# New DRAM layout for the mixed activations, and reordered preparation of the combined output weights in the output projection

A Trainium2 kernel in Tile, reviewed for correctness before it was run.

## The reference

~~~python
import math
import jax, jax.numpy as jnp
from jax import lax
import numpy as np
D_MODEL = 1024
BATCH = 1
SEQ = 2048
DEPTH = 1
GRID_W = 64
MIX_WIDTH = 2 * D_MODEL
HG_WIDTH = MIX_WIDTH // 2
HG_HEAD_DIM = 128
HG_HEADS = HG_WIDTH // HG_HEAD_DIM
HG_CHUNK = 32
NA_WIDTH = MIX_WIDTH - HG_WIDTH
NA_HEAD_DIM = 64
NA_HEADS = NA_WIDTH // NA_HEAD_DIM
NA_ROWS_MAX = 8
NA_KC = 16
NA_SPAN = 2 * NA_KC
IN_COLS = 5 * HG_WIDTH + 4 * NA_WIDTH
ADA_COLS = 3 * D_MODEL
DEEPNORM_ALPHA = (2 * DEPTH) ** 0.25
DEEPNORM_BETA = (8 * DEPTH) ** -0.25
LN_EPS = 1e-5
RMS_EPS = 1e-6
kernel_name = "hymba_hgrn2_natten_deepnorm_encoder"
def _layernorm(x):
    xf = x.astype(jnp.float32)
    mu = jnp.mean(xf, axis=-1, keepdims=True)
    var = jnp.mean(jnp.square(xf - mu), axis=-1, keepdims=True)
    return (xf - mu) * lax.rsqrt(var + LN_EPS)
def _rmsnorm(x, g):
    xf = x.astype(jnp.float32)
    return xf * lax.rsqrt(jnp.mean(jnp.square(xf), axis=-1, keepdims=True) + RMS_EPS) * g.astype(jnp.float32)
def _hgrn2_lower_bounds(lb_logits):
    p = jax.nn.softmax(lb_logits.astype(jnp.float32), axis=0)
    cs = jnp.cumsum(p, axis=0)
    return cs - cs[0:1]
def _hgrn2_chunk_scan(q, k, v, log_f):
    B, H, S, DK = q.shape
    DV = v.shape[-1]
    C = HG_CHUNK
    N = S // C
    q, k, log_f = (t.reshape(B, H, N, C, DK) for t in (q, k, log_f))
    v = v.reshape(B, H, N, C, DV)
    b = jnp.cumsum(log_f, axis=3)
    b_mid = b[:, :, :, C // 2 - 1:C // 2]
    b_last = b[:, :, :, C - 1:]
    scores = jnp.einsum('bhntd,bhnsd->bhnts', q * jnp.exp(b - b_mid), k * jnp.exp(b_mid - b))
    lower_tri = jnp.tril(jnp.ones((C, C), dtype=bool))
    scores = jnp.where(lower_tri, scores, 0.0)
    o_intra = jnp.einsum('bhnts,bhnsv->bhntv', scores, v)
    q_inter = q * jnp.exp(b)
    k_end = k * jnp.exp(b_last - b)
    decay = jnp.exp(b_last[:, :, :, 0])
    def step(state, xs):
        qc, kc, vc, dc = xs
        o = jnp.einsum('bhtd,bhdv->bhtv', qc, state)
        state = dc[..., None] * state + jnp.einsum('bhtd,bhtv->bhdv', kc, vc)
        return state, o
    xs = tuple(jnp.moveaxis(t, 2, 0) for t in (q_inter, k_end, v, decay))
    _, o_inter = lax.scan(step, jnp.zeros((B, H, DK, DV), q.dtype), xs)
    o = o_intra + jnp.moveaxis(o_inter, 0, 2)
    return o.reshape(B, H, S, DV)
def _hgrn2_branch(q_in, i_in, zf_fw, zf_bw, g_in, lb_fw, lb_bw, norm_g):
    B, S, _ = q_in.shape
    def heads(t):
        return t.astype(jnp.float32).reshape(B, S, HG_HEADS, HG_HEAD_DIM).transpose(0, 2, 1, 3)
    q = heads(q_in)
    v = heads(i_in)
    def direction(z, lb, flip):
        f = heads(lb + (1.0 - lb) * jax.nn.sigmoid(z.astype(jnp.float32)))
        qq, vv = q, v
        if flip:
            f, qq, vv = (jnp.flip(t, axis=2) for t in (f, q, v))
        o = _hgrn2_chunk_scan(qq, 1.0 - f, vv, jnp.log(f))
        return jnp.flip(o, axis=2) if flip else o
    o = direction(zf_fw, lb_fw, False) + direction(zf_bw, lb_bw, True)
    o = _rmsnorm(o.transpose(0, 2, 1, 3), norm_g).reshape(B, S, HG_WIDTH)
    return o.astype(g_in.dtype) * jax.nn.silu(g_in)
def _neighbourhood_attention(q, k, v, rpb):
    B, H, R, W, dh = q.shape
    KR = min(NA_ROWS_MAX, R)
    nqb = W // NA_KC
    qc = jnp.arange(W)
    cs = jnp.clip(qc - NA_KC // 2, 0, W - NA_KC)
    ks = jnp.minimum(cs[::NA_KC], W - NA_SPAN)
    key_cols = ks[:, None] + jnp.arange(NA_SPAN)
    qcols = qc.reshape(nqb, NA_KC)
    cs_b = cs.reshape(nqb, NA_KC)
    kc3 = key_cols[:, None, :]
    col_mask = (kc3 >= cs_b[:, :, None]) & (kc3 < cs_b[:, :, None] + NA_KC)
    col_off = jnp.clip(kc3 - qcols[:, :, None] + NA_KC - 1, 0, 2 * NA_KC - 2)
    col_bias = rpb.astype(jnp.float32)[:, :, col_off]
    scale = NA_HEAD_DIM ** -0.5
    def one_row(r):
        rs = jnp.clip(r - KR // 2, 0, R - KR)
        k_rows = lax.dynamic_slice_in_dim(k, rs, KR, axis=2)
        v_rows = lax.dynamic_slice_in_dim(v, rs, KR, axis=2)
        k_blk = jnp.take(k_rows, key_cols, axis=3)
        v_blk = jnp.take(v_rows, key_cols, axis=3)
        q_row = lax.dynamic_index_in_dim(q, r, axis=2, keepdims=False).reshape(B, H, nqb, NA_KC, dh)
        s = jnp.einsum('bhjqd,bhrjcd->bhjqrc', q_row, k_blk).astype(jnp.float32) * scale
        row_off = rs + jnp.arange(KR) - r + NA_ROWS_MAX - 1
        bias = jnp.take(col_bias, row_off, axis=1).transpose(0, 2, 3, 1, 4)
        s = jnp.where(col_mask[:, :, None, :], s + bias[None], -jnp.inf)
        p = jax.nn.softmax(s.reshape(B, H, nqb, NA_KC, KR * NA_SPAN), axis=-1)
        p = p.reshape(B, H, nqb, NA_KC, KR, NA_SPAN).astype(v.dtype)
        o = jnp.einsum('bhjqrc,bhrjcd->bhjqd', p, v_blk)
        return o.reshape(B, H, W, dh)
    return lax.map(one_row, jnp.arange(R))
def setup_inputs(seed: int = 0) -> dict:
    key = jax.random.key(seed)
    ks = jax.random.split(key, 12)
    f32 = jnp.float32
    x = jax.random.normal(ks[0], (BATCH, SEQ, D_MODEL), f32)
    c = jax.random.normal(ks[1], (BATCH, D_MODEL), f32)
    ada_w = jax.random.normal(ks[2], (DEPTH, D_MODEL, ADA_COLS), f32) * D_MODEL ** -0.5
    ada_b = jax.random.normal(ks[3], (DEPTH, ADA_COLS), f32) * 0.02
    w_in = jax.random.normal(ks[4], (DEPTH, D_MODEL, IN_COLS), f32) * D_MODEL ** -0.5
    lb_logits = jax.random.normal(ks[5], (2, DEPTH, HG_WIDTH), f32)
    hg_norm_g = 1.0 + 0.02 * jax.random.normal(ks[6], (DEPTH, HG_HEAD_DIM), f32)
    rpb = jax.random.normal(ks[7], (DEPTH, NA_HEADS, 2 * NA_ROWS_MAX - 1, 2 * NA_KC - 1), f32) * 0.1
    w_out = jax.random.normal(ks[8], (DEPTH, MIX_WIDTH, D_MODEL), f32) * (MIX_WIDTH ** -0.5 * DEEPNORM_BETA)
    ln_g = 1.0 + 0.02 * jax.random.normal(ks[9], (DEPTH, D_MODEL), f32)
    ln_b = 0.02 * jax.random.normal(ks[10], (DEPTH, D_MODEL), f32)
    return {"x": x, "c": c, "ada_w": ada_w, "ada_b": ada_b, "w_in": w_in, "lb_logits": lb_logits,
            "hg_norm_g": hg_norm_g, "rpb": rpb, "w_out": w_out, "ln_g": ln_g, "ln_b": ln_b}
def reference(x, c, ada_w, ada_b, w_in, lb_logits, hg_norm_g, rpb, w_out, ln_g, ln_b):
    B, S, D = x.shape
    R = S // GRID_W
    lb_fw_all = _hgrn2_lower_bounds(lb_logits[0])
    lb_bw_all = _hgrn2_lower_bounds(lb_logits[1])
    c_act = jax.nn.silu(c)
    split_pts = np.cumsum([HG_WIDTH] * 5 + [NA_WIDTH] * 3).tolist()
    def na_heads(t):
        return t.reshape(B, R, GRID_W, NA_HEADS, NA_HEAD_DIM).transpose(0, 3, 1, 2, 4)
    for l in range(DEPTH):
        mod = c_act @ ada_w[l] + ada_b[l]
        shift, scale, gate = jnp.split(mod, 3, axis=-1)
        h = (_layernorm(x) * (1.0 + scale[:, None, :]) + shift[:, None, :]).astype(x.dtype)
        proj = h @ w_in[l]
        q_h, i_h, zf_fw, zf_bw, g_h, q_n, k_n, v_n, g_n = jnp.split(proj, split_pts, axis=-1)
        y_hg = _hgrn2_branch(q_h, i_h, zf_fw, zf_bw, g_h, lb_fw_all[l], lb_bw_all[l], hg_norm_g[l])
        o_na = _neighbourhood_attention(na_heads(q_n), na_heads(k_n), na_heads(v_n), rpb[l])
        o_na = o_na.transpose(1, 0, 3, 2, 4).reshape(B, S, NA_WIDTH)
        y_na = o_na * jax.nn.silu(g_n)
        y = jnp.concatenate([y_hg, y_na], axis=-1) @ w_out[l]
        z = DEEPNORM_ALPHA * x + gate[:, None, :] * y
        x = (_layernorm(z) * ln_g[l] + ln_b[l]).astype(x.dtype)
    return x
_drawn_inputs = setup_inputs
def setup_inputs(seed=0):
    import zlib
    import numpy as np
    out = dict(_drawn_inputs(seed))
    spreads = {}
    factors = {'ada_b': 4.584, 'hg_norm_g': 68.912, 'rpb': 62.222, 'ln_g': 22.032, 'ln_b': 23.242}
    for name, (base, spread) in spreads.items():
        noise = np.random.default_rng([zlib.crc32(name.encode()), seed]).standard_normal(out[name].shape)
        drawn = base * np.exp(spread * noise) if base else spread * noise
        out[name] = __import__('jax').numpy.asarray(drawn.astype(out[name].dtype))
    for name, factor in factors.items():
        out[name] = (out[name] * factor).astype(out[name].dtype)
    return out
~~~

## The kernel before

This version passed the check below.

Parts that the change does not touch are left out, as marked.

~~~python
import math
from contextlib import ExitStack, contextmanager
from itertools import chain
import concourse.bass as bass
import concourse.tile as tile
from concourse import mybir
from concourse.masks import make_identity
from concourse._compat import with_exitstack
F32 = mybir.dt.float32
F32R = mybir.dt.float32r
U32 = mybir.dt.uint32
AF = mybir.ActivationFunctionType
ALU = mybir.AluOpType
PSUM = bass.MemoryType.PSUM
D = 1024
SEQ = 2048
P = 128
KT = D // P
HALF = 1024
GRP = 512
NHEAD = 8
NPAIR = 8
GW = 64
BIG = -1.0e30
ECAP = 1.0e18
ALPHA = 2.0 ** 0.25
LN_EPS = 1e-5
PRI = 1500
RMS_EPS = 1e-6
KS = (0, 8, 24, 32)
WR = 4
AHEAD = 10
@with_exitstack
def body(ctx: ExitStack, tc: tile.TileContext, t):
    nc = tc.nc
    dve, act, pool, pe = nc.vector, nc.scalar, nc.gpsimd, nc.tensor
    dma = nc.sync.dma_start
    x, out = t["x"], t["out"]
    cp = ctx.enter_context(tc.tile_pool(name="cp", bufs=1))
    pp = ctx.enter_context(tc.tile_pool(name="pp", bufs=2, space=PSUM))
    main = ctx.enter_context(ExitStack())
    hp = main.enter_context(tc.tile_pool(name="hp", bufs=1))
    wp = main.enter_context(tc.tile_pool(name="wp", bufs=2))
    sh = main.enter_context(tc.tile_pool(name="sh", bufs=2))
    cur = {}
    @contextmanager
    def psum_phase(name, psb, pmap={}):
        with tc.tile_pool(name="p" + name, bufs=1, space=PSUM, reuse_waits="tile") as q:
            cur.update(psum=q, ps=psb, map=pmap)
            yield
    @contextmanager
    def phase(name, bufs, smap={}):
        with tc.tile_pool(name=name, bufs=1, reuse_waits="tile") as p:
            cur.update(pool=p, bufs=bufs, smap=smap)
            yield
    def dram(name, shape, dt=F32):
        if name in t:
            return t[name]
        return nc.dram_tensor(name, shape, dt, kind="Internal").ap()
    yq = [dram(f"yq{i}", (16, P, 512)) for i in range(4)]
    part_d = dram("part_d", (12, P, 512))
    gate_d = dram("gate_d", (8, P))
    c_d = dram("c_d", (D,))
    hs = [dram(f"hs{k}", (P, 2, HALF)) for k in range(KT)]
    op_d = [dram(f"op{i}", (P, HALF)) for i in range(NHEAD)]
    qb_d = [dram(f"qb{i}", (P, 2, HALF)) for i in range(NHEAD)]
    sg_d = [dram(f"sgd{i}", (P, HALF)) for i in range(NHEAD)]
    nq_d = [dram(f"nq{i}", (P, 512)) for i in range(NPAIR)]
    nk_d = [dram(f"nk{i}", (P, 768)) for i in range(NPAIR)]
    nv_d = [dram(f"nv{i}", (SEQ, 256)) for i in range(4)]
    ng_d = [dram(f"ng{i}", (P, 512)) for i in range(NPAIR)]
    nb_d = dram("nb_d", (120, 3072))
    tedge = dram("tedge", (NPAIR, 3, 16, 15, 2, 32))
    tint = dram("tint", (NPAIR, 3, 16, 22, 2, 32))
    cnt = [0]
    def nm(s):
        cnt[0] += 1
        return f"{s}_{cnt[0]}"
    def tl(tag, dt=F32, shape=None):
        if tag in cur["smap"]:
            tag = cur["smap"][tag]
            return sh.tile([P, 512], dt, tag=tag, name=nm(tag), bufs=SH[tag])
        return cur["pool"].tile([P, 512] if shape is None else shape, dt, tag=tag, name=nm(tag), bufs=cur["bufs"].get(tag, 1))
    def y_store(i, tok, yv, dma=dma):
        at = yq[i // 4][tok // P:tok // P + 4, :, i % 4 * P:(i % 4 + 1) * P]
        dma(at.rearrange("a p b -> p a b"), yv.rearrange("p (a b) -> p a b", b=P))
    def short(dt=F32):
        return tl("s", dt)
    def ps(tag="mx"):
        if tag == "pj":
            return pp.tile([P, 512], F32, tag=tag, name=nm("pj"))
        tag = cur["map"].get(tag, tag)
        return cur["psum"].tile([P, 512], F32, tag=tag, name=nm("ps"), bufs=cur["ps"][tag])
    act.preload_act_table_set("natural_log_exp_and_others")
    ident = cp.tile([P, P], F32, name="ident")
    make_identity(nc, ident)
    ones = cp.tile([P, P], F32R, name="ones")
    pool.memset(ones.bitcast(F32), 1.0)
    eps_ln = cp.tile([P, 1], F32, name="eps_ln")
    pool.memset(eps_ln, LN_EPS)
    eps_rms = cp.tile([P, 1], F32, name="eps_rms")
    pool.memset(eps_rms, RMS_EPS)
    adab = cp.tile([P, 24], F32, name="adab")
    adab1 = cp.tile([P, KT], F32, name="adab1")
    shift = cp.tile([P, KT], F32, name="shift")
    scale1 = cp.tile([P, KT], F32, name="scale1")
    gatec = cp.tile([P, KT], F32, name="gatec")
# ... lines 108 to 110 left out
    def mod_silu():
        c8, r = (cp.tile([P, KT], F32, name=n) for n in ("c8", "c8r"))
# ... lines 113 to 132 left out
    gsum = cp.tile([P, KT], F32, name="gsum")
# ... lines 134 to 141 left out
    def gate_sum(m):
        at = adab[:, 16 + m:17 + m]
        for i, dst in enumerate((gsum[:, m:m + 1], gatec[:, m:m + 1])):
            w = mod[m][i]
            pinned(dve.tensor_tensor_reduce(w, w, mod["h"][i], scale=1.0, scalar=at, op0=ALU.mult, op1=ALU.add, accum_out=dst))
            at = dst
        if m == KT - 1:
            dma(gate_d.rearrange("m p -> p m"), gatec)
    def rstd_of(dst, var):
        n = dst.shape[1]
        v = cp.tile([P, n], F32, tag=f"rs_v{n}", name=nm("v"), bufs=2)
        dve.tensor_scalar(v, var, 1.0, LN_EPS, op0=ALU.mult, op1=ALU.add)
        l = cp.tile([P, n], F32, tag=f"rs_l{n}", name=nm("l"), bufs=2)
# ... lines 155 to 169 left out
    def x_stat(mv, xs, i, pin=lambda x: x):
        st = cp.tile([P, 2, 6], F32, tag="bnst", name=nm("bnst"), bufs=4)
# ... lines 172 to 174 left out
    def x_rates(mv):
        r = cp.tile([P, 4], F32, tag="xr", name=nm("xr"), bufs=2)
        rstd_of(r, mv[:, :, 1])
        b = cp.tile([P, 4], F32, tag="xb", name=nm("xb"), bufs=2)
        dve.scalar_tensor_tensor(b, mv[:, :, 0], -1.0, r, op0=ALU.mult, op1=ALU.mult)
        return mv, r, b
    def x_mv():
        return cp.tile([P, 4, 2], F32, tag="xmv", name=nm("xmv"), bufs=2)
# ... lines 183 to 211 left out
    def h_alloc():
        for g in range(2):
            for k in range(KT):
                for s in range(2):
                    hts[g, k, s] = hp.tile([P, GRP], F32R, tag=f"h{g}_{k}_{s}", name=nm("h"))
    def load_split(src, nb, alloc=None, pri=PRI, raws=None):
        his, los = [], []
        with tc.high_priority(offset=pri):
            for i in range(nb):
                raw = raws() if raws else wp.tile([P, 512], F32, tag="wraw", name=nm("wr"), bufs=WR)
                dma(raw, src(i))
                if alloc:
                    hi, lo = alloc("wh"), alloc("wl")
                else:
                    hi = wp.tile([P, 512], F32R, tag="whi", name=nm("wh"), bufs=4)
                    lo = wp.tile([P, 512], F32R, tag="wlo", name=nm("wl"), bufs=4)
# ... lines 228 to 237 left out
    def vproj(src, dst, half, feed=None, fine=False):
        his, los = feed.take(4) if feed else load_split(lambda i: src[:, i * 512:(i + 1) * 512], 4)
        for t2 in range(2):
            pzs = [ps("pj"), ps("pj")]
            for k in range(KT):
# ... lines 243 to 249 left out
                if k % 2:
                    if fine and k == KT - 1:
                        yield None
                    if k == KT - 1:
                        for tp, pz in enumerate(pzs):
                            v = tl("vo")
                            with tc.high_priority(offset=PRI):
                                (pinned if half else lambda x: x)(act.activation(v, pz, AF.Copy))
                                r0 = half * HALF + (t2 * 2 + tp) * 256
# ... lines 259 to 263 left out
    lbt = cp.tile([P, 16], F32, name="lbt")
    l1m = cp.tile([P, 16], F32, name="l1m")
    lg = cp.tile([P, 16], F32, name="lbl")
# ... lines 267 to 274 left out
    normg = cp.tile([P, 1], F32, name="normg")
    sfb, pdb, pd_i, msk = [], [], [0], {}
    def hgrn_init():
        p = cur["pool"]
        msk["mskd"] = p.tile([P, 3, 32], F32, tag="mskd", name="mskd")
        dma(msk["mskd"], t["mskd"])
        for i in range(2):
            b = p.tile([P, 2 * P], F32, tag=f"pdb{i}", name=f"pdb{i}")
            pool.memset(b, 0.0)
            pdb.append(b)
        for u in range(NHEAD):
            sfb.append(p.tile([P, P], F32, tag=f"sfb{u}", name=f"sfb{u}"))
    def sigmoid(e):
        dve.tensor_scalar_min(e, e, ECAP)
        act.activation(e, e, AF.Ln, bias=1.0)
        act.activation(e, e, AF.Exp, scale=-1.0)
    def rms_out(u, g, o_sb, sg, tok, rest=False):
        sq = tl("t")
        act.activation(sq, o_sb, AF.Square)
# ... lines 294 to 306 left out
        dve.tensor_mul(r, r, o_sb)
        yv = tl("t")
        dve.tensor_tensor(yv, r, sg, op=ALU.mult)
        y_store(u, tok, yv)
    def v4(tl, b):
        return tl.rearrange("p (n c) -> p n c", c=b)
    HCOL = (("f", 2048), ("b", 3072), ("q", 0), ("i", 1024), ("g", 4096))
    KUS = 0.68
    def hgrn_dense(u, half, bygroup=False, reload=None, feed=None):
        st = {"e": {}, "q": {}, "v": {}, "sg": {}}
        def out(n, g, pz):
            if n in "fb":
                with tc.high_priority(offset=PRI):
                    e = tl("e")
                    act.activation(e, pz, AF.Exp, scale=-1.0)
                st["e"][int(n == "b"), g] = e
            elif n == "q":
                with tc.high_priority(offset=PRI):
                    q = tl("q")
                    act.activation(q, pz, AF.Copy)
                st["q"][g] = q
            elif n == "i":
                with tc.high_priority(offset=PRI):
                    v = tl("vo")
                    act.activation(v, pz, AF.Copy)
                st["v"][g] = v
            else:
                with tc.high_priority(offset=PRI):
                    gt = tl("gt")
                    act.activation(gt, pz, AF.Copy, scale=normg[:, 0:1])
# ... lines 337 to 360 left out
    HTOT = 2 * len(HCOL) * KT * KUS
    def hgrn(u, half, st, tail):
        zs, qs, sgs, vts = st["e"], st["q"], st["sg"], st["v"]
        S = {}
# ... lines 365 to 368 left out
        def rates(d, g):
# ... lines 370 to 372 left out
            L = tl("g")
# ... lines 374 to 478 left out
        def masked(pa, pb, first):
            pm = tl("pm")
            with tc.high_priority(offset=PRI if first else 0):
                return masked_parts(pm, pa, pb)
        def masked_parts(pm, pa, pb):
# ... lines 484 to 503 left out
        for g in range(2):
# ... lines 505 to 521 left out
            if first:
                held = tl("t")
                with tc.high_priority(offset=PRI):
                    act.activation(held, pu, AF.Copy)
                pu = held
# ... lines 527 to 550 left out
    HSUM = 54
    def hgrn_tail(u, half, sgs, ubs, decs, qibs, os_, decb_all):
        R = None
        if half == 0:
            ds_ = tl("dsuf", shape=[P, 8])
            pool.memset(ds_[:, 7:8], 1.0)
            for b in range(6, -1, -1):
                dve.tensor_mul(ds_[:, b:b + 1], ds_[:, b + 1:b + 2], decb_all[:, b + 1:b + 2])
        obs = {}
        for g in (1, 0):
            po = os_[g]
            pend = []
            for b in range(3, -1, -1):
# ... lines 564 to 573 left out
                R = rn
# ... lines 575 to 611 left out
    def bias_fill():
        bigt = tl("big", shape=[P, 448])
        pool.memset(bigt, BIG)
        rows = tint.rearrange("a j q r h k -> (a j q) (r h k)").rearrange("(x y) m -> y x m", y=P)
        src = bigt.rearrange("p (o m) -> p o m", o=1).to_broadcast([P, 3, 448])
        pinned(dma(rows[:, :, 0:448], src))
        pinned(dma(rows[:, :, 960:1408], src))
    def bias_rows():
        rp = cp.tile([120, 62], F32, name="rp")
        for hh in range(2):
            src = t["rpb"][0, hh * 15, 0:1]
            pinned(dma(rp[:, hh * 31:hh * 31 + 31], bass.AP(src.tensor, src.offset, [[930, 8], [31, 15], [1, 31]])))
        return rp
    def bias_tables(rp):
        nbt = tl("nb", shape=[P, 3072])
        pool.memset(nbt, BIG)
        def put(j, i0, i1, kc0, dk, s0, ds):
            n = i1 - i0
            o = j * 1024 + i0 * 64 + kc0
            dst = bass.AP(nbt.tensor, nbt[:, o:o + 1].offset, [[nbt.ap[0][0], 120], [64 + dk, n], [32, 2], [1, 16]])
            src = bass.AP(rp.tensor, rp[:, s0:s0 + 1].offset, [list(rp.ap[0]), [ds, n], [31, 2], [1, 16]])
            pinned(dve.tensor_scalar(dst, src, 8.0, None, op0=ALU.mult))
# ... lines 634 to 643 left out
    JT = (0, 1, 1, 2)
# ... lines 645 to 683 left out
    NCOL = (("q", 5120), ("k", 6144), ("g", 8192))
# ... lines 685 to 690 left out
    class Feed:
        def __init__(self, cts):
            self.cts, self.raws, self.tiles = cts, [], []
        def load(self, n):
            while len(self.raws) < min(n, len(self.cts)):
                wv = t["w_in"][self.cts[len(self.raws)]]
                with tc.high_priority(offset=PRI):
                    self.raws.append([])
                    for i in range(2):
                        raw = wp.tile([P, 512], F32, tag="wraw", name=nm("wr"), bufs=WR)
                        dma(raw, wv[:, i * 512:(i + 1) * 512])
                        self.raws[-1].append(raw)
        def split(self, n):
            self.load(n)
            while len(self.tiles) < min(n, len(self.cts)):
                self.tiles.append(([], []))
                for raw in self.raws[len(self.tiles) - 1]:
                    hi = wp.tile([P, 512], F32R, tag="whi", name=nm("wh"), bufs=4)
                    lo = wp.tile([P, 512], F32R, tag="wlo", name=nm("wl"), bufs=4)
# ... lines 710 to 713 left out
    class Chunks:
        def __init__(self, srcs):
            self.srcs, self.raws, self.tiles, self.taken, self.due = srcs, [], [], 0, []
        def load(self, n):
            while len(self.raws) < min(n, len(self.srcs)):
                with tc.high_priority(offset=PRI):
                    raw = wp.tile([P, 512], F32, tag="wraw", name=nm("wr"), bufs=WR)
                    dma(raw, self.srcs[len(self.raws)])
                    self.raws.append(raw)
        def split(self, ahead=WR):
# ... lines 724 to 727 left out
            hi = wp.tile([P, 512], F32R, tag="whi", name=nm("wh"), bufs=4)
            lo = wp.tile([P, 512], F32R, tag="wlo", name=nm("wl"), bufs=4)
# ... lines 730 to 743 left out
    class Part:
        def __init__(self, feed, at, s):
            self.feed, self.at, self.s = feed, at, s
        def __getitem__(self, i):
# ... lines 748 to 755 left out
    def first_stream(st, feed):
# ... lines 757 to 761 left out
        for n, c in NCOL0:
            his, los = feed.take(2)
            for g in range(2):
                if st.raws[n][g]:
                    todo = [(n, g)]
                    continue
                pz = ps("pj")
                for k in range(KT):
# ... lines 770 to 780 left out
    def natten_stream(p, half, feed=None, bygroup=False):
        raws = {n: [None, None] for n, _ in NCOL}
        def gen():
            for gs in ((0,), (1,)) if bygroup else ((0, 1),):
                for n, c in NCOL:
                    if feed:
                        i = feed.at
                        feed.at += 1
                        feed.split(i + 1)
                        feed.load(i + 2)
# ... lines 791 to 804 left out
    NLEN = 2 * len(NCOL) * KT * KUS
    VLEN = 8 * 2.9
# ... lines 807 to 810 left out
    TILE = ((0, 11), (4, 15), (12, 15), (20, 12))
    KIND = ("top", "mid", "mid", "bot")
    KBASE = (0, 4)
    KPIECE = (((0, 8, 0, 0), (8, 12, 1, 0)), ((0, 8, "k0", 0), (8, 12, "k1", 0), (12, 16, 0, 0), (16, 20, 0, 256), (20, 28, 1, 0)))
    KC, KW = (0, 8, 24, 40), (24, 32, 32, 24)
    def crows(R, j):
        return 5 if j in (0, 3) and TILE[R][1] == 15 else 4
    VROWS = ([[(j, 0, c) for j in range(4)] for c in range(3)],
# ... lines 819 to 822 left out
    class Prep:
# ... lines 824 to 860 left out
        def v(self, c, tag=None):
            vt = tl(tag or ("V2" if c > 4 else "V"))
            for i, (j, R, e) in enumerate(VROWS[self.half][c]):
                row, n = (TILE[R][0] + e * crows(R, j), crows(R, j))
                n = min(n, TILE[R][0] + TILE[R][1] - row) if j in (0, 3) else n
                src = nv_d[self.p // 2][row * GW + KC[j], self.p % 2 * P:self.p % 2 * P + 1]
                dma(vt[0:n * KW[j], i * P:(i + 1) * P], bass.AP(src.tensor, src.offset, [[GW * 256, n], [256, KW[j]], [1, P]]))
                self.V[row, j, n] = vt[0:n * KW[j], i * P:(i + 1) * P]
        def gate(self, R):
# ... lines 870 to 876 left out
        def piece(self, n, g):
            if n == "k":
                self.k(g)
                dma(nk_d[self.p][:, 256:768] if g else nk_d[self.p][:, 0:256], self.raws[n][g] if g else self.raws[n][g][:, 256:512])
            elif g:
                dma({"q": nq_d, "g": ng_d}[n][self.p], self.raws[n][g])
            elif n == "q":
                self.q(0)
            else:
# ... lines 886 to 891 left out
    class Natten:
# ... lines 893 to 897 left out
        def scores(self, R, j):
# ... lines 899 to 917 left out
            def shifted(hh):
                s, sc = pbuf[pb_i[0] % len(pbuf)], scs[hh]
                pb_i[0] += 1
                mx = cp.tile([P, 3], F32, tag="mx", name=nm("mx"), bufs=6)
# ... lines 922 to 928 left out
            def shares(hh):
                s, mx = out[hh], mxs[hh]
                dve.reciprocal(mx[:, 2:3], mx[:, 1:2])
                dve.tensor_scalar(s[:, 0:nk], s[:, 0:nk], mx[:, 2:3], 1.0, op0=ALU.mult, op1=ALU.mult)
            with tc.high_priority(offset=PRI):
                if self.half:
                    for hh in range(2):
# ... lines 936 to 945 left out
        def turned(self, R, j, ss):
# ... lines 947 to 949 left out
            for hh, s in enumerate(ss):
# ... lines 951 to 953 left out
                pt = tl("pt")
                with tc.high_priority(offset=PRI):
                    if hh == 0:
                        dve.tensor_copy(pt[0:cw, 0:nch * P], ptp[0:cw, 0:nch * P])
# ... lines 958 to 961 left out
        def sums(self, R, j, pts):
# ... lines 963 to 976 left out
            if self.left[R] == 0:
                yv = tl("yv")
                y4 = yv.rearrange("p (r j c) -> p j r c", j=4, c=16)
                o4 = self.po[R].rearrange("p (j r c) -> p j r c", j=4, c=16)[:, :, ::-1, :]
                s4 = self.st.sg[R].rearrange("p (r j c) -> p j r c", j=4, c=16)
                with tc.high_priority(offset=PRI):
                    for j in range(4):
                        dve.tensor_tensor(y4[:, j], o4[:, j], s4[:, j], op=ALU.mult)
                y_store(8 + self.p, R * 512, yv, nc.gpsimd.dma_start if self.half and self.p == 7 and R == 3 else dma)
    def prep_now(st):
        if st.p == 7:
# ... lines 988 to 1029 left out
    SH = {"e": 8, "q": 4, "vt": 4, "gt": 2, "sg": 4, "bk": 4}
    HPS = ({"tr": 1, "pu": 1, "pa": 1, "pb": 1, "po": 2}, {"ss": "po", "pc": "po"})
    NPS = {"sc": 2, "pt": 2, "po": 2}
    HB = {"c": 3, "qi0": 1, "qi1": 2, "v": 2, "pm": 1, "ub": 1, "Sf": 5, "Sb": 5, "pd": 1, "dec": 4, "decb": 1, "dsuf": 1, "g": 3, "ei": 1, "de": 2, "ke": 1, "kx": 1, "qx": 1, "x": 4, "t": 2, "cl": 4, "rh": 1, "rl": 1}
    SB_ = {"ada": 4, "x": 16, "nb": 1}
    NB0 = {"V": 6, "pbuf": 4, "pt": 4, "yv": 1, "bias": 3, "x": 8, "s": 3}
    NB1 = {"V": 6, "pbuf": 4, "pt": 4, "bias": 3, "Q": 6}
    SMS = {"raw": "e", "s": "sg", "w0": "bk", "w1": "q", "w2": "vt", "w2l": "gt", "vo": "vt"}
    SM0 = {"raw": "e", "Q": "q", "sg": "sg", "e": "e", "q": "q", "vo": "vt", "gt": "gt"}
    SMH = {"V0": "gt", "e": "e", "q": "q", "vo": "vt", "gt": "gt", "sg": "sg", "raw": "e", "bk": "bk"}
    SM1 = {"raw": "e", "sg": "sg", "vo": "vt", "yv": "vt", "bk": "bk", "V2": "q", "wr": "vt", "wr2": "gt", "wr3": "bk"}
    def startup():
        dma(adab, t["ada_b"])
# ... lines 1043 to 1233 left out
    BTOT = NLEN + 2 * VLEN
# ... lines 1235 to 1262 left out
    h_alloc()
    with psum_phase("n0", NPS), tc.manual_schedule(engines={mybir.EngineType.PE}):
        with phase("st", SB_, SMS), tc.manual_schedule(engines={getattr(mybir.EngineType, e) for e in ("PE", "SP", "Activation", "DVE")}):
            raws, feed, first = startup()
        with phase("n0", NB0, SM0):
            natten_init(4, 0)
            st = first_half(raws, feed, first)
    def reload(g):
        for k in range(KT):
            for s in range(2):
                hts[g, k, s] = hp.tile([P, GRP], F32R, tag=f"h{g}_{k}_{s}", name=nm("h"))
                dma(hts[g, k, s].bitcast(F32), hs[k][:, s, g * GRP:(g + 1) * GRP])
    with psum_phase("h", *HPS), phase("h", HB, SMH), tc.manual_schedule(engines={mybir.EngineType.PE}):
        hgrn_init()
        tail = iter(())
# ... lines 1278 to 1292 left out
    def wo_load(n, *ks):
        for k in ks:
            wraws[k, n] = tl("wr2" if k in (4, 5) else "wr3" if (k, n) in ((6, 0), (7, 0)) else "wr")
            dma(wraws[k, n], t["w_out"][k * P:(k + 1) * P, n * 512:(n + 1) * 512])
    def wo_split(n, *ks):
        for k in ks:
            hi, lo = (hp.tile([P, GRP], F32R, tag=f"h{1 - n}_{k}_{s}", name=nm("wo")) for s in range(2))
            tc.keep_in_program_order(act.activation(hi, wraws[k, n], AF.Copy))
            dve.tensor_tensor(lo, wraws[k, n], hi, op=ALU.subtract)
            wo[k, n] = (hi, lo)
    def y_raw(tt, q):
        raw = wp.tile([P, 512], F32, tag="wraw", name=nm("yr"), bufs=WR)
        dma(raw, yq[q][tt])
        return raw
    def y_load(tt, q, alloc=None):
        raw = y_raw(tt, q)
        if alloc:
            hi, lo = alloc(), alloc()
        else:
            hi = wp.tile([P, 512], F32R, tag="whi", name=nm("yh"), bufs=4)
            lo = wp.tile([P, 512], F32R, tag="wlo", name=nm("yl"), bufs=4)
        act.activation(hi, raw, AF.Copy)
        pool.tensor_tensor(lo, raw, hi, op=ALU.subtract)
        return hi, lo
    yraws, yhl = {}, {}
    def y_early(*tts):
        for tt in tts:
            for q in range(2):
                yraws[tt, q] = y_raw(tt, q)
    def y_split(*tts):
        for tt in tts:
            for q in range(2):
                hi = wp.tile([P, 512], F32R, tag="whi", name=nm("yh"), bufs=4)
                lo = wp.tile([P, 512], F32R, tag="wlo", name=nm("yl"), bufs=4)
                tc.keep_in_program_order(act.activation(hi, yraws[tt, q], AF.Copy))
                dve.tensor_tensor(lo, yraws[tt, q], hi, op=ALU.subtract)
                yhl[tt, q] = hi, lo
    def y_mm(pz, n, q, yhl, i, first, last):
        kk = slice(i * P, (i + 1) * P)
        yh, yl = yhl
        wh, wl = wo[q * 4 + i, n]
        pe.matmul(pz, yh[:, kk], wh, start=first, stop=False)
        pe.matmul(pz, yh[:, kk], wl, start=False, stop=False)
        pe.matmul(pz, yl[:, kk], wh, start=False, stop=last)
    def part_mm(tt, bank="pj"):
        pz = ps(bank)
        for q in range(2):
            for i in range(4):
                y_mm(pz, 1, q, yhl[tt, q], i, q == 0 and i == 0, q == 1 and i == 3)
                if q == 1 and i == 3:
                    parts[tt] = evac(pz)
# ... lines 1344 to 1358 left out
    def w2_load(name, i, tag):
        n, k = {"B11": (0, 9), "B12": (1, 9), "B21": (0, 13), "B22": (1, 13), "P0": (0, 8), "P1": (1, 8), "R0": (0, 12), "R1": (1, 12)}[name]
        raw = tl(tag)
        dma(raw, t["w_out"][(k + i) * P:(k + i + 1) * P, n * 512:(n + 1) * 512])
        w2raw[name, i] = raw
    def w2_tiles(name, i, tag=None):
        w2[name, i] = tuple(tl(tag or f"{name}_{i}_{x}", F32R) for x in range(2))
        return w2[name, i]
    def w2_split(name, i, tag=None):
        hi, lo = w2.get((name, i)) or w2_tiles(name, i, tag)
        act.activation(hi, w2raw[name, i], AF.Copy)
        dve.tensor_tensor(lo, w2raw[name, i], hi, op=ALU.subtract)
        w2[name, i] = hi, lo
    def w2_combine(name, i):
        a, b, new = {"T1": ("B12", "B11", True), "T2": ("B22", "T1", True), "T3": ("B22", "B12", False), "T4": ("B21", "T2", False)}[name]
        to = tl("wt") if new else w2raw[b, i]
        dve.tensor_tensor(to, w2raw[a, i], w2raw[b, i], op=ALU.subtract)
        w2raw[name, i] = to
    SR = slice(P, 4 * P)
    class OutPair:
        USE = {"11": "B11", "12": "B21", "S2": "T2", "S1": "T1", "S3": "T3", "22": "T4", "S4": "B22"}
        RAWS = {"11": (("22a", 1, 3), ("21", 1, 2), ("11", 0, 2)), "12": (("12", 0, 3),), "22": (("22", 1, 3),), "G00": (("G00", 0, 0),), "G01": (("G01", 0, 1),),
                "G10": (("G10", 1, 0),), "G11": (("G11", 1, 1),)}
        TILES = ("11", "S1", "S2", "G00", "12", "S3", "G01", "S4", "22", "G10", "G11")
        STEPS = ("P11", "PS1", "p11", "PS2", "p11", "G00", "P12", "p12", "PS3", "G01", "PS4", "p21", "P22", "p22", "G10", "G11")
        def __init__(self, a, b, cst):
            self.tt, self.part, self.cst = (a, b), a < 12, cst
            self.raw, self.hl, self.xt, self.st, self.mv, self.ran = {}, {}, {}, {}, {}, set()
        def fetch(self, name):
            for m, a, q in self.RAWS.get(name, ()):
                self.raw[m] = wp.tile([P, 512], F32, tag="wraw", name=nm("yr"), bufs=WR)
                dma(self.raw[m], yq[q][self.tt[a]])
        def prepare(self, name):
            r = self.raw
            if name == "S1":
                r["S1"] = tl("S1")
                dve.tensor_tensor(r["S1"][:, SR], r["21"][:, SR], r["22a"][:, SR], op=ALU.add)
                dve.tensor_tensor(r["21"][:, SR], r["11"][:, SR], r["21"][:, SR], op=ALU.subtract)
            elif name == "S2":
                dve.tensor_tensor(r["11"][:, SR], r["S1"][:, SR], r["11"][:, SR], op=ALU.subtract)
            elif name == "S4":
                dve.tensor_tensor(r["12"][:, SR], r["12"][:, SR], r["11"][:, SR], op=ALU.subtract)
            src = r[{"S2": "11", "S3": "21", "S4": "12"}.get(name, name)]
            c = SR if name in ("S1", "S2", "S4") else slice(0, 512)
            hi = wp.tile([P, 512], F32R, tag="whi", name=nm("yh"), bufs=4)
            lo = wp.tile([P, 512], F32R, tag="wlo", name=nm("yl"), bufs=4)
            act.activation(hi[:, c], src[:, c], AF.Copy)
            pool.tensor_tensor(lo[:, c], src[:, c], hi[:, c], op=ALU.subtract)
            self.hl[name] = hi, lo
        def start(self):
# ... lines 1409 to 1415 left out
        def three(self, bank, hl, kk, w, start=False, stop=False):
            yh, yl = hl
            wh, wl = w
            pe.matmul(bank, yh[:, kk], wh, start=start, stop=False, skip_group_check=True)
            pe.matmul(bank, yh[:, kk], wl, start=False, stop=False, skip_group_check=True)
            pe.matmul(bank, yl[:, kk], wh, start=False, stop=stop, skip_group_check=True)
        def run(self, step, last):
            kind, name = step[0], step[1:]
            if step == "PS1":
                self.W = ps("W")
                self.seed(1, self.W)
            banks = ((self.X, self.V), (self.Y, getattr(self, "W", None)))
            self.ran.add(name)
            if kind == "P":
                bank = {"11": self.X, "12": self.X, "S1": self.Z, "S2": self.Y, "S3": self.Y, "22": self.Y, "S4": self.V}[name]
                for i in range(3):
                    self.three(bank, self.hl[name], slice((i + 1) * P, (i + 2) * P), w2[self.USE[name], i], name in ("11", "S1") and i == 0, i == 2)
            elif kind == "p":
                a, q = int(name[0]) - 1, int(name[1]) - 1
                for n in range(2):
                    if step == "p11" and n == ("S2" in self.ran):
                        continue
                    self.three(banks[a][n], self.hl["S3" if name == "21" else name], slice(0, P), w2["PR"[q] + str(n), 0], n == 1 and q == 0 and not self.part, True)
            else:
                a, q = int(name[0]), int(name[1])
                both = range(1 if self.part else 2)
                for n, i in [(n, i) for n in (1, 0) for i in range(4)] if last and a else [(n, i) for i in range(4) for n in both]:
                    self.three(banks[a][n], self.hl[step], slice(i * P, (i + 1) * P), wo[q * 4 + i, n], False, True)
            with tc.high_priority(offset=PRI):
                if step == "P11":
                    act.activation(self.Y, self.X, AF.Copy)
                elif step == "PS2":
                    self.t12 = tl("u")
                    act.activation(self.t12, self.Y, AF.Copy)
                    dve.tensor_tensor(self.t12, self.Z, self.t12, op=ALU.add)
                elif step == "PS3":
                    self.t22 = tl("u")
                    act.activation(self.t22, self.Y, AF.Copy)
                    dve.tensor_tensor(self.t22, self.Z, self.t22, op=ALU.add)
            if step == "G01":
                self.done(0, 0, self.X, None)
            if step == "PS4":
                self.done(0, 1, self.V, self.t12)
                self.normed(0)
            if step == "p22" and self.part:
                self.done(1, 1, self.W, self.t22)
            if step == "G11":
                if not self.part:
                    self.done(1, 1, self.W, self.t22)
                self.done(1, 0, self.Y, None)
                self.normed(1)
        def rows(self, a):
# ... lines 1468 to 1470 left out
            self.st[a] = cp.tile([P, 2, 6], F32, tag="bnst", name=nm("bnst"), bufs=4)
        def done(self, a, n, bank, tmp):
            gt, xt = self.cst[0], self.xt[a, n]
            with tc.high_priority(offset=PRI):
                if tmp is None:
                    tmp = tl("u")
# ... lines 1477 to 1482 left out
        def normed(self, a):
            mv = cp.tile([P, 2], F32, tag="bnmv", name=nm("bnmv"), bufs=4)
            dve.bn_aggr(mv, self.st[a])
            v = cp.tile([P, 1], F32, tag="bnv", name=nm("bnv"), bufs=4)
            dve.tensor_scalar(v, mv[:, 1:2], 1.0, LN_EPS, op0=ALU.mult, op1=ALU.add)
            self.mv[a] = mv, v
        def scaled(self, a):
            gt, lng, lnb = self.cst
            xt, (mv, v) = [self.xt[a, 0], self.xt[a, 1]], self.mv[a]
            r, l = (cp.tile([P, 1], F32, tag=f"bn{z}", name=nm("bnr"), bufs=4) for z in "rl")
# ... lines 1493 to 1504 left out
    NE = 7
    LU = 6
    LP = 0
    with psum_phase("n1", NPS), phase("n1", NB1, SM1), tc.manual_schedule(engines={mybir.EngineType.PE}):
        natten_init(4, 1)
        st = st0
# ... lines 1511 to 1521 left out
        feed = Feed(cts)
        feed.at = 0
        for u in range(8):
            nxt, extra = None, None
# ... lines 1526 to 1538 left out
            weave(natten_woven(st, nxt, pipe, extra), dense, total, 24, rest=u == 7)
            st = nxt
        m, r, c, pts = pipe.pop(0)
        m.sums(r, c, pts)
        turn(pipe, 1)
        for _ in dense:
            pass
        m, r, c, pts = pipe.pop(0)
        m.sums(r, c, pts)
    SMO = {"raw": "sg", "lnc": "sg", "lnd": "gt", "u": "vt", "S1": "vt", "wt": "vt", "we": "e", "wq": "q", "xt": "q", "wb": "bk", "part": "gt"}
    EN = mybir.EngineType
    with psum_phase("wo", {"X": 1, "V": 1, "Y": 2, "Z": 1, "W": 1}), phase("wo", {}, SMO), tc.manual_schedule(engines={EN.PE, EN.SP}):
        def w2_make(i):
            w2_split("B11", i)
            w2_combine("T1", i)
            w2_split("T1", i)
            w2_combine("T2", i)
            w2_split("T2", i)
            w2_combine("T3", i)
            w2_split("T3", i)
            w2_split("B21", i)
            w2_combine("T4", i)
            if i == 0:
                for name in ("P0", "P1", "R0", "R1"):
                    w2_split(name, 0)
                w2_split("T4", 0, "we")
                w2_split("B22", 0, "wb")
            elif i == 1:
                w2_split("B22", 1, "wb")
                w2_split("T4", 1, "we")
            else:
                w2_split("T4", 2, "we")
                w2_split("B22", 2, "we")
        def lead(*tts):
            with tc.high_priority(offset=PRI):
                for tt in tts:
                    for q in range(2):
                        yhl[tt, q] = y_load(tt, q)
        for name in ("B21", "T3"):
            w2_tiles(name, 2)
        for name in ("B11", "B12", "B21", "B22"):
            w2_load(name, 0, "we")
        for name in ("B11", "B12"):
            w2_load(name, 1, "we")
        lead(9)
        for name in ("P0", "P1", "R0", "R1"):
            w2_load(name, 0, "wb")
        lead(10)
        for name in ("B11", "B12", "B21", "B22"):
            w2_load(name, 2, "wq")
        for tt in (NE - 2, NE - 1):
            part_store(tt)
        for name in ("B21", "B22"):
            w2_load(name, 1, "we")
        for tt in range(7, 12):
            for _ in part_mm(tt, "Y"):
                pass
            i = tt - 7
            if i == 0:
                lead(11)
            if i > 2:
                continue
            with tc.high_priority(offset=PRI if i < 2 else 0):
                w2_make(i)
        cst = []
        pairs = [OutPair(a, a + 1, cst) for a in (12, 0, 2, 4, 6, 8, 10, 14)]
        order = [(pr, m) for pr in pairs for m in pr.TILES]
        at = {(id(pr), m): i for i, (pr, m) in enumerate(order)}
        fetched, made = [0], [0]
        def fetch_to(n):
            while fetched[0] < min(n, len(order)):
                pr, m = order[fetched[0]]
                pr.fetch(m)
                fetched[0] += 1
        def make_to(n):
# ... lines 1614 to 1627 left out
            row = ps("pj")
            act.activation(row, cst[2][i], AF.Copy)
            cst[2][i] = row
        AHEAD2, DEEP = 2, 3
        for p, pr in enumerate(pairs):
            if p == 0:
                pr.start()
            for z, step in enumerate(pr.STEPS):
                i = at[id(pr), step if step[0] == "G" else "S3" if step == "p21" else step[1:]]
                make_to(i + AHEAD2 + 1)
                fetch_to(i + AHEAD2 + DEEP)
                pr.run(step, pr is pairs[-1])
                if step == "PS2":
                    pr.rows(0)
                if step == "PS1" and p:
                    pairs[p - 1].scaled(1)
                if step == "PS3" and p:
                    pairs[p - 1].store(1)
                if step == "P22":
                    pr.scaled(0)
                if step == "PS4":
                    pr.rows(1)
                if step == "p22" and p + 1 < len(pairs):
                    pairs[p + 1].start()
                if step == "G11":
                    pr.store(0)
        pairs[-1].scaled(1)
        pairs[-1].store(1)
def _arrays(inp):
    import numpy as np
    f = {k: np.asarray(v) for k, v in inp.items()}
    a = {}
    a["x"] = f["x"].reshape(SEQ, D)
    a["c"] = f["c"].reshape(P, KT)
    w = f["ada_w"].reshape(D, 24, P).transpose(1, 2, 0)
# ... lines 1663 to 1678 left out
def kernel(**inputs):
# ... lines 1680 to 1683 left out
    for name, a in _arrays(inputs).items():
        arrays[f"in_{name}"] = a
        t[name] = nc.dram_tensor(f"in_{name}", a.shape, mybir.dt.from_np(a.dtype), kind="ExternalInput").ap()
    t["out"] = nc.dram_tensor("out_0", (SEQ, D), F32, kind="ExternalOutput").ap()
    with tile.TileContext(nc, schedule_with_timeline_sim=True) as tc:
        body(tc, t)
    r = _run(nc, [arrays], core_ids=[0])
    return r.results[0]["out_0"].reshape(1, SEQ, D)
~~~

## The change

The four `yq` scratch tensors become channel-major, `(P, 4, SEQ)`. Each branch then stores a plain 512-token run per partition, and the output projection gathers a 128-token tile as four blocks. `w2_make` is regrouped so that it prepares one kind of combined weight for all three blocks at a time, in the order in which the first output pair consumes them. The last group (T4 and B22) is deferred until after that pair's first step. The low halves of the leading activation tiles move from GpSimd to VectorE, and the weight work loses its priority boost.

~~~diff
--- before.py
+++ after.py
@@ -56,9 +56,9 @@
     def dram(name, shape, dt=F32):
         if name in t:
             return t[name]
         return nc.dram_tensor(name, shape, dt, kind="Internal").ap()
-    yq = [dram(f"yq{i}", (16, P, 512)) for i in range(4)]
+    yq = [dram(f"yq{i}", (P, 4, SEQ)) for i in range(4)]
     part_d = dram("part_d", (12, P, 512))
     gate_d = dram("gate_d", (8, P))
     c_d = dram("c_d", (D,))
     hs = [dram(f"hs{k}", (P, 2, HALF)) for k in range(KT)]
@@ -81,10 +81,9 @@
             tag = cur["smap"][tag]
             return sh.tile([P, 512], dt, tag=tag, name=nm(tag), bufs=SH[tag])
         return cur["pool"].tile([P, 512] if shape is None else shape, dt, tag=tag, name=nm(tag), bufs=cur["bufs"].get(tag, 1))
     def y_store(i, tok, yv, dma=dma):
-        at = yq[i // 4][tok // P:tok // P + 4, :, i % 4 * P:(i % 4 + 1) * P]
-        dma(at.rearrange("a p b -> p a b"), yv.rearrange("p (a b) -> p a b", b=P))
+        dma(yq[i // 4][:, i % 4, tok:tok + 512], yv)
     def short(dt=F32):
         return tl("s", dt)
     def ps(tag="mx"):
         if tag == "pj":
@@ -1301,19 +1300,16 @@
             dve.tensor_tensor(lo, wraws[k, n], hi, op=ALU.subtract)
             wo[k, n] = (hi, lo)
     def y_raw(tt, q):
         raw = wp.tile([P, 512], F32, tag="wraw", name=nm("yr"), bufs=WR)
-        dma(raw, yq[q][tt])
+        dma(raw.rearrange("p (a b) -> p a b", b=P), yq[q][:, :, tt * P:(tt + 1) * P])
         return raw
-    def y_load(tt, q, alloc=None):
+    def y_load(tt, q, eng):
         raw = y_raw(tt, q)
-        if alloc:
-            hi, lo = alloc(), alloc()
-        else:
-            hi = wp.tile([P, 512], F32R, tag="whi", name=nm("yh"), bufs=4)
-            lo = wp.tile([P, 512], F32R, tag="wlo", name=nm("yl"), bufs=4)
+        hi = wp.tile([P, 512], F32R, tag="whi", name=nm("yh"), bufs=4)
+        lo = wp.tile([P, 512], F32R, tag="wlo", name=nm("yl"), bufs=4)
         act.activation(hi, raw, AF.Copy)
-        pool.tensor_tensor(lo, raw, hi, op=ALU.subtract)
+        eng.tensor_tensor(lo, raw, hi, op=ALU.subtract)
         return hi, lo
     yraws, yhl = {}, {}
     def y_early(*tts):
         for tt in tts:
@@ -1386,9 +1382,9 @@
             self.raw, self.hl, self.xt, self.st, self.mv, self.ran = {}, {}, {}, {}, {}, set()
         def fetch(self, name):
             for m, a, q in self.RAWS.get(name, ()):
                 self.raw[m] = wp.tile([P, 512], F32, tag="wraw", name=nm("yr"), bufs=WR)
-                dma(self.raw[m], yq[q][self.tt[a]])
+                dma(self.raw[m].rearrange("p (a b) -> p a b", b=P), yq[q][:, :, self.tt[a] * P:(self.tt[a] + 1) * P])
         def prepare(self, name):
             r = self.raw
             if name == "S1":
                 r["S1"] = tl("S1")
@@ -1547,34 +1543,43 @@
         m.sums(r, c, pts)
     SMO = {"raw": "sg", "lnc": "sg", "lnd": "gt", "u": "vt", "S1": "vt", "wt": "vt", "we": "e", "wq": "q", "xt": "q", "wb": "bk", "part": "gt"}
     EN = mybir.EngineType
     with psum_phase("wo", {"X": 1, "V": 1, "Y": 2, "Z": 1, "W": 1}), phase("wo", {}, SMO), tc.manual_schedule(engines={EN.PE, EN.SP}):
-        def w2_make(i):
-            w2_split("B11", i)
-            w2_combine("T1", i)
-            w2_split("T1", i)
-            w2_combine("T2", i)
-            w2_split("T2", i)
-            w2_combine("T3", i)
-            w2_split("T3", i)
-            w2_split("B21", i)
-            w2_combine("T4", i)
-            if i == 0:
-                for name in ("P0", "P1", "R0", "R1"):
+        def w2_make(step):
+            if step == 0:
+                for i in range(3):
+                    w2_split("B11", i)
+                for i in range(3):
+                    w2_combine("T1", i)
+                    w2_split("T1", i)
+            elif step == 1:
+                for i in range(3):
+                    w2_combine("T2", i)
+                    w2_split("T2", i)
+                for name in ("P0", "P1"):
                     w2_split(name, 0)
+            elif step == 2:
+                for i in range(3):
+                    w2_split("B21", i)
+                for name in ("R0", "R1"):
+                    w2_split(name, 0)
+                for i in range(3):
+                    w2_combine("T3", i)
+                    w2_split("T3", i)
+            else:
+                for i in range(3):
+                    w2_combine("T4", i)
                 w2_split("T4", 0, "we")
                 w2_split("B22", 0, "wb")
-            elif i == 1:
                 w2_split("B22", 1, "wb")
                 w2_split("T4", 1, "we")
-            else:
                 w2_split("T4", 2, "we")
                 w2_split("B22", 2, "we")
         def lead(*tts):
             with tc.high_priority(offset=PRI):
                 for tt in tts:
                     for q in range(2):
-                        yhl[tt, q] = y_load(tt, q)
+                        yhl[tt, q] = y_load(tt, q, dve)
         for name in ("B21", "T3"):
             w2_tiles(name, 2)
         for name in ("B11", "B12", "B21", "B22"):
             w2_load(name, 0, "we")
@@ -1595,11 +1600,9 @@
                 pass
             i = tt - 7
             if i == 0:
                 lead(11)
-            if i > 2:
-                continue
-            with tc.high_priority(offset=PRI if i < 2 else 0):
+            if i < 3:
                 w2_make(i)
         cst = []
         pairs = [OutPair(a, a + 1, cst) for a in (12, 0, 2, 4, 6, 8, 10, 14)]
         order = [(pr, m) for pr in pairs for m in pr.TILES]
@@ -1636,8 +1639,10 @@
                 i = at[id(pr), step if step[0] == "G" else "S3" if step == "p21" else step[1:]]
                 make_to(i + AHEAD2 + 1)
                 fetch_to(i + AHEAD2 + DEEP)
                 pr.run(step, pr is pairs[-1])
+                if p == 0 and z == 0:
+                    w2_make(3)
                 if step == "PS2":
                     pr.rows(0)
                 if step == "PS1" and p:
                     pairs[p - 1].scaled(1)
~~~

## The check

The check is the build for the chip, then a run in the instruction-level simulator with its race detector on. The run must end, and the outputs must be finite and agree with the reference within bounds. The ways it can end:

A. it passes
B. a data race: two accesses to the same memory (SBUF, PSUM or DRAM) that nothing orders, a PSUM bank conflict among them
C. a semaphore race: a wait that different increments can meet, or an increment or clear that is not ordered with a wait and can change what the wait sees
D. deadlock or hang: instructions wait on each other for ever, whether the build finds the cycle, the simulator stops, or the run times out
E. NaN or inf turns up in an output or on the way
F. wrong values: finite, but they differ from the reference by more than the check allows
G. a read of memory that was never written or still holds another tile's data, or an access out of bounds
H. the build refuses the kernel: no space, an operand or instruction that the hardware rules do not allow, or a check of the builder such as low-precision accumulation
I. the chip stops the program with an error

## The review, before the run

**Layout.** The old store put `yv[p, a*128+b]` at `yq[tok/128+a, p, (i%4)*128+b]`. The new one puts it at `yq[p, i%4, tok+a*128+b]`.
- Both readers, `y_raw` and `fetch`, take `yq[q][:, :, tt*P:(tt+1)*P]` into `raw` viewed as `p a b`. Column `kk*128+b` is therefore still channel block kk, token `tt*128+b`, and `y_mm` and `three` slice it as before.
- Shapes agree: `[P,512]` to `[P,512]`, and `[P,4,128]` to `[P,4,128]`. No SBUF view steps partitions in a later dimension.
- Coverage is complete: 16 channel blocks times four 512-token stores fill all four tensors.
- Tile orders the DRAM writes and reads, as for `hs`, which already uses strided slices. If its overlap test is coarse, it only adds edges backwards in program order, which alone cannot form a cycle with SP in program order; slot waits are counted below.

**`y_load`.** The new `eng` argument is required, and the only shown caller passes `dve`. A caller in the omitted lines would raise an error at build. `y_early` and `y_split` go through `y_raw`, so they are unaffected.

**Values.** T1 = B12−B11 and T2 = B22−T1 go to new tiles. T3 overwrites B12 in step 2, after T1 read it in step 0. T4 overwrites T2 in step 3, after T2 was split in step 1. B21 is split in step 2 and B22 in step 3, and neither raw is overwritten. The arithmetic is unchanged.

**Availability to PE.** P11 needs B11 and PS1 needs T1 (step 0). p11 needs P0/P1 and PS2 needs T2 (step 1). P12, p12 and PS3 need B21, R and T3 (step 2). PS4 and P22 need B22 and T4, made by `w2_make(3)` at `p == 0 and z == 0`, before either. No lookup in `w2` comes early.

**Slots.** This is the place that deserves the least trust, because lifetimes grew.
- `vt` has 4. T1_0, T1_1, T1_2 and T2_0 fill it. T2_1 takes T1_0's slot, free after T1_0's split and the T2_0 combine. T2_2 takes T1_1's.
- Three T2 raws now live until step 3, leaving one slot. Before `w2_make(3)`, `make_to(3)` prepares "11", "S1" and "S2", and only `tl("S1")` needs `vt`. It takes T1_2's slot, freed by the T2_2 combine. The first `u` comes at PS2, after the T4 splits are issued. The count is exactly four, with no cycle.
- `e` has 8, all filled by B11, B12, B21 and B22 of blocks 0 and 1. Step 3 needs eight: T4_0, T4_1, T4_2 and B22_2, hi and lo each. B11, B12 and B21 are released by T1, T3 and T4, which gives six. B22_0 and B22_1 are split into `wb` before T4_1, T4_2 and B22_2 need slots, which gives the last two.
- `bk` has 4, holding P0, P1, R0 and R1, all split by step 2. B22_0 and B22_1 then take two each.
- `q` has 4 raws of block 2, all finished by the end of step 3. `xt` is first wanted by `rows(0)` after PS2.
- `wraw` has 4. `fetch_to(5)` wants five, and the fifth waits for `22a`, released by the S1 preparation, which does not depend on step 3.
- `whi`/`wlo` have 4 each. `lead(9)`, `lead(10)` and `lead(11)` wait for `part_mm(7)`, `part_mm(8)` and `part_mm(9)`, which stand after them in the code; none of these waits for the combined weights.

**SBUF space.** The private tags are the same 38 tiles, created in another order, so the total does not change.

**Engines and priorities.** Only PE and SP are held to program order, and their relative order of dependent work stays sound. Moving `lo` to DVE adds no unordered access, since Tile places the semaphores. Dropping the boost changes timing only.

**PSUM.** Bank tags, start flags and PE order are untouched. The Y seed in P11 still lands on banks that `part_mm` wrote.

Chances: A 0.89, B 0.02, C 0.01, D 0.03, E 0.005, F 0.015, G 0.01, H 0.015, I 0.005.

Forecast: A

## The result

The version passed the check. It also gave the right result on a Trainium2 chip.

## Which parts matter

Each of these was run through the same check:

- the change without its part at lines 60 to 60 (from `yq = [dram(f"yq{i}", (16, P, 512)) for i in range(4)]`) of the kernel before: was refused by the build ("AssertionError: in_.size() = 65536, out.size() = 8192 in_.shape = (128, 512), out.shape = (16, 512) /   line 1252, in weave: cum += next(mix) /   line 1011, in natten_woven: m.sums(r, c, pts)")
- the change without its part at lines 85 to 86 (from `at = yq[i // 4][tok // P:tok // P + 4, :, i % 4 * P:(i % 4 + 1) * P]`) of the kernel before: was refused by the build ("AssertionError: in_.size() = 65536, out.size() = 2048 in_.shape = (128, 4, 128), out.shape = (4, 4, 128) /   line 1253, in weave: cum += next(mix) /   line 1012, in natten_woven: m.sums(r, c, pts)")
- the change without its part at lines 1305 to 1390 (from `dma(raw, yq[q][tt])`) of the kernel before: was refused by the build ("AssertionError: in_.size() = 8192, out.size() = 65536 in_.shape = (4, 2048), out.shape = (128, 512) /   line 1252, in weave: cum += next(mix) /   line 1016, in natten_woven: f(*a)")

## Why

**The scratch layout.** The allocation, the one writer and the two readers moved together.
- `y_store` now puts `yv[p, a*128+b]` at `yq[i//4][p, i%4, tok+a*128+b]`.
- `y_raw` and `fetch` read `[:, :, tt*P:(tt+1)*P]` into `raw` viewed as `p (a b) -> p a b`, so column `kk*128+b` is still channel block kk at token `tt*128+b`. The slices in `y_mm` and `three` need no change.

Three runs tested this coupling, and the build refused each one.
- With the old allocation, the new store addresses `out.shape = (16, 512)`, 8192 elements against 65536.
- With the old store, the slice is `out.shape = (4, 4, 128)` against `(128, 4, 128)`.
- With the old reader, the source is `in_.shape = (4, 2048)` against `(128, 512)`.

Each half-made change has a different element count, so it cannot pass quietly. A slip that keeps the count would get past that size check and could give wrong values (not run).

**In-place weights.** Regrouping by kind keeps the order of dependent steps within each block (the B21 split now stands ahead of T3, which does not use B21). `w2_combine("T3", i)` overwrites `w2raw["B12", i]` in step 2, after T1 read it in step 0. `w2_combine("T4", i)` overwrites the T2 tile in step 3, after `w2_split("T2", i)` in step 1. T3 placed before T1 would feed T1 a changed B12 (not run).

**Lookup against deferral.** `run` looks up `w2[self.USE[name], i]` while the kernel is being built. B22 is first needed by `PS4` and T4 by `P22`. `w2_make(3)` runs once, after `P11` of the first pair, ahead of both. Placed after `PS4`, it would leave the B22 entries for blocks 0, 1 and 2 missing at that step (not run).

**Slots of `vt` (four).** T1_0, T1_1, T1_2 and T2_0 fill it. T2_1 and T2_2 follow T1_0 and T1_1. The three T2 tiles stay live, as T4, until the T4 splits in step 3. In that span only `tl("S1")` needs a slot, and it takes T1_2's, released by the T2_2 combine, which is earlier in the code. The first `u` comes at `PS2`, after `w2_make(3)`.

**Slots of `e` (eight).** The raws of blocks 0 and 1 fill it. Step 3 asks for eight tiles: hi and lo of T4_0, T4_1, T4_2 and B22_2. B11, B12 and B21 give back six. The last two come from B22_0 and B22_1, whose splits into `wb` stand earlier in step 3 than the `we` split of B22_2. `wb` has its four slots once P0, P1, R0 and R1 are split, by step 2.

**SP in program order.** `fetch_to(5)` wants five `wraw` tiles where there are four. The fifth waits for `22a`, released by the preparation of S1, which `make_to(3)` reaches earlier in the code. Of the weight work, S1 needs nothing later than step 1, so this load does not wait on `w2_make(3)`.

**Engine and priority.** `eng.tensor_tensor(lo, raw, hi, op=ALU.subtract)` has the same operands on VectorE, and Tile places its semaphores. The lost priority boost changes when ready work is taken, not what it depends on.

**Not settled.** No run isolated the regrouping, the deferral, the VectorE move or the priority change; the span left out in the third run also covers `y_load`, but that build stopped earlier, at the reader's DMA. That these are safe rests on the passing run and the counts above; the body of `make_to` is among the lines left out.

## On a chip

The version gave the right result on a Trainium2 chip, so nothing stayed open there for the inputs used. One place that rests on the state of PSUM is the ScalarE copy into `self.Y` that later matmuls add to: the Trainium skill's PSUM page says that only TensorE changes the `has_written` bits, and `part_mm(tt, "Y")` has written those banks earlier in this kernel. No timing is shown.

## The review in hindsight

The forecast of A was right. The step that decided it was the slot count under longer lifetimes: the review named it as the place of least trust and closed it tag by tag, down to "The count is exactly four, with no cycle" for `vt` and the last two `e` slots coming from B22_0 and B22_1. The three part-left-out runs bear out its shape check of the new layout: the mixes of old and new sides that were run do not even build. Its element mapping is borne out by the passing run, not by those three.

One phrase is loose. It says "Three T2 raws now live until step 3", but T4 is formed in the same tiles, so they are held until the T4 splits inside step 3. The review does use that later point when it places the first `u` "after the T4 splits are issued", so the count stands.

## What to carry to other kernels

When a DRAM scratch tensor changes layout, list its allocation, every writer and every reader, and map one element through all of them. Here each part left out was refused by a size check, but a permutation of the same size would get past that check. When a loop is regrouped from per block to per kind, recount the live tiles of each shared tag and confirm that every slot waited for is released by work that does not depend on the waiter. Check also that in-place results still come after the last read of the tile they replace.
